# A change to a kernel

A Trainium2 kernel in Tile. Each change is traced through the code before it is run; then its result is given, and at the end why.

## The inputs

From the reference program:

~~~python
D_MODEL = 1024
BATCH = 1
SEQ = 512
DEPTH = 1
ROPE_THETA = 500000.0
EPS = 1e-6
Q_BLOCK = 128
NEG = -1e30
MLA_HEADS = 8
MLA_NOPE = 64
MLA_ROPE = 32
MLA_QK = MLA_NOPE + MLA_ROPE
MLA_V = 64
MLA_Q_LORA = 768
MLA_KV_LORA = 256
NSA_HEADS = 8
NSA_KV_GROUPS = 2
NSA_REP = NSA_HEADS // NSA_KV_GROUPS
NSA_HEAD = 64
NSA_ROT = NSA_HEAD // 4
CMP_LEN = 32
CMP_STRIDE = 16
CMP_HIDDEN = 256
SEL_LEN = 64
SEL_TOP = 8
SEL_Q_BLOCK = 64
WINDOW = 256
N_NSA_BRANCH = 3
FORCE_BONUS = 1e4
KV_W = NSA_KV_GROUPS * NSA_HEAD
N_BRANCH = 2
D_FF = -(-8 * D_MODEL // (3 * 256)) * 256
N_MOD = 6
IN_SIZES = (MLA_Q_LORA, MLA_KV_LORA, MLA_ROPE, NSA_HEADS * NSA_HEAD,
            KV_W, KV_W, KV_W, KV_W, KV_W, KV_W,
            NSA_HEADS * N_NSA_BRANCH, D_MODEL, D_MODEL)
D_IN = sum(IN_SIZES)
DEPTH_2 = 2
HEAD_DIM = 64
N_HEADS = D_MODEL // HEAD_DIM
N_HEADS_A = N_HEADS // 4
N_HEADS_B = N_HEADS // 4
N_HEADS_C = N_HEADS - N_HEADS_A - N_HEADS_B
WIDTH_A = N_HEADS_A * HEAD_DIM
def setup_inputs(seed=0):
    out = dict(first_inputs(seed))
    for name, value in second_inputs(seed + 1).items():
        if name != "x":
            out[name + "_2"] = value
    return out
def setup_inputs(seed=0):
    import zlib
    import numpy as np
    out = dict(_drawn_inputs(seed))
    spreads = {}
    factors = {'norm1_gain': 8.0,
     'mla_q_a_gain': 8.0,
     'mla_kv_a_gain': 8.0,
     'mla_q_gain': 8.0,
     'mla_k_gain': 8.0,
     'nsa_q_gain': 8.0,
     'nsa_kc_gain': 8.0,
     'nsa_ks_gain': 8.0,
     'nsa_kw_gain': 8.0,
     'cmp_pos_k': 8.0,
     'cmp_w1_k': 3.048,
     'cmp_w2_k': 3.172,
     'cmp_pos_v': 4.097,
     'norm2_gain': 7.092,
     'g_mix_2': 2.992,
     'lambda_k1_2': 4.108,
     'lambda_q2_2': 2.84,
     'g_diff_2': 42.848,
     'g_ffn_2': 7.945,
     'conv_b_2': 15.498,
     'g_final_2': 22.924}
    for name, (base, spread) in spreads.items():
        noise = np.random.default_rng([zlib.crc32(name.encode()), seed]).standard_normal(out[name].shape)
        drawn = base * np.exp(spread * noise) if base else spread * noise
        out[name] = __import__('jax').numpy.asarray(drawn.astype(out[name].dtype))
    for name, factor in factors.items():
        out[name] = (out[name] * factor).astype(out[name].dtype)
    return out
~~~

## The kernel

This version passes the check below. Parts that the changes do not touch are left out, as marked.

~~~python
import math
from contextlib import ExitStack
import concourse.bass as bass
import concourse.tile as tile
from concourse import mybir
from concourse._compat import with_exitstack
F32 = mybir.dt.float32
F32R = mybir.dt.float32r
I32 = mybir.dt.int32
AF = mybir.ActivationFunctionType
OP = mybir.AluOpType
AX = mybir.AxisListType
PSUM = bass.MemoryType.PSUM
S = 512
D = 1024
KD = D // 128
NB = S // 128
# ... lines 18 to 21 left out
INV = [
# ... lines 23 to 30 left out
C2 = 0.03125
C3 = math.floor((TWO_PI - C1 - C2) * 2.0 ** 20) / 2.0 ** 20
C4 = TWO_PI - C1 - C2 - C3
# ... lines 34 to 62 stand in the diff
RB = (0.24, 0.1, 0.1)
AT1 = (0, 6, 6, 6)
NA = (20, 25)
# ... lines 66 to 68 left out
WOUT = ("C", "AB")
@with_exitstack
def blocks_kernel(ctx: ExitStack, tc: tile.TileContext, A, out):
    nc = tc.nc
    V, SC, G, PE = nc.vector, nc.scalar, nc.gpsimd, nc.tensor
    cp = ctx.enter_context(tc.tile_pool(name="const", bufs=1))
    rp = ctx.enter_context(tc.tile_pool(name="raw", bufs=RAWS))
    wp = ctx.enter_context(tc.tile_pool(name="wsp", bufs=4))
    up = ctx.enter_context(tc.tile_pool(name="u", bufs=US))
    sp = ctx.enter_context(tc.tile_pool(name="small", bufs=12))
    pp = ctx.enter_context(tc.tile_pool(name="psum", bufs=2, space=PSUM))
    def U(shape=(128, 512), dt=F32, name="u"):
        return up.tile(list(shape), dt, name=name, tag="u")
    def SM(shape, name="sm"):
        w = 1
        for d in shape[1:]:
            w *= d
        if w <= 48:
            return sp.tile(list(shape), F32, name=name, tag="sm", bufs=16)
        return sp.tile(list(shape), F32, name=name, tag="sl", bufs=4)
    def PS(tag, shape=(128, 512), bufs=2):
        return pp.tile(list(shape), F32, name="ps_" + tag, tag=tag, bufs=bufs)
    def PD(shape=(128, 512)):
        return PS("d", shape, 2)
    def mm(o, l, r, start, stop):
        PE.matmul(o, lhsT=l, rhs=r, start=start, stop=stop)
    def tr(o, i):
        n = i.shape[0]
        PE.transpose(o, i, ident[:n, :n])
# ... lines 98 to 100 left out
    def f32(ap):
        return ap.bitcast(F32)
    def flat(t):
        return t.rearrange("p a b -> p (a b)")
    def raw_load(src, r0, nk, c0, n):
        t = rp.tile([128, nk, n], F32, name="raw", tag="raw")
        nc.sync.dma_start(
            out=t, in_=src[r0:r0 + 128 * nk, c0:c0 + n].rearrange("(k p) n -> p k n", p=128)
        )
        return t
# ... lines 111 to 114 left out
    def split(raw, eng=None, ins=None):
        if eng is None:
            eng = {"V": V, "G": G}[turn["pattern"][turn["i"] % len(turn["pattern"])]]
            turn["i"] += 1
        hi = wp.tile(list(raw.shape), F32R, name="whi", tag="whi")
        lo = wp.tile(list(raw.shape), F32R, name="wlo", tag="wlo")
        with ExitStack() as after:
            for i in gate:
                after.enter_context(tc.issue_after(i))
            a = SC.copy(hi, raw)
            b = eng.tensor_tensor(lo, raw, f32(hi), op=OP.subtract)
        if ins is not None:
            ins[:] = [a, b]
        return hi, lo
    def fm_weights(src, nk, c0, ncols, r0=0):
        for c in range(c0, c0 + ncols, 256):
            n = min(256, c0 + ncols - c)
            step = 1024 // n
            tiles = [[] for _ in range(n // 128)]
            for k0 in range(0, nk, step):
                k = min(step, nk - k0)
                hi, lo = split(raw_load(src, r0 + 128 * k0, k, c, n))
                for i in range(k):
                    for q in range(n // 128):
                        cs = slice(128 * q, 128 * q + 128)
# ... lines 140 to 142 left out
    def fm_start(parts, nk, X, nh=1):
        ps = [[PS(t, bufs=n) for t, n in (("d", 2), ("s", 3))] for _ in parts]
        ws = {}
# ... lines 146 to 162 left out
    def fm_product(src, nk, c0, ncols, X, evac, r0=0, m0=0):
        for m, tiles in fm_weights(src, nk, c0 + 128 * m0, ncols - 128 * m0, r0):
            m += m0
            ps = PD()
            n = len(tiles)
            for j, (k, hi, lo) in enumerate(tiles):
                xh, xl = X[k]
                mm(ps, hi, xh, j == 0, False)
                mm(ps, hi, xl, False, False)
                mm(ps, lo, xh, False, j == n - 1)
                yield 0.64
            evac(m, ps)
    def fm_halves(src, nk, c0, X, evac, r0=0):
        ws = [t for _, t in fm_weights(src, nk, c0, 256, r0)]
# ... lines 177 to 187 left out
    def tm_product(src, nk, cols, X, evac):
        n = sum(w for _, w in cols)
        step = min(nk, 1024 // n)
        parts = []
        def load(k0):
            k = min(step, nk - k0)
            raw = rp.tile([128, k, n], F32, name="raw", tag="raw")
            o = 0
            for c0, w in cols:
                nc.sync.dma_start(
                    out=raw[:, :, o:o + w],
                    in_=src[128 * k0:128 * (k0 + k), c0:c0 + w].rearrange("(k p) n -> p k n", p=128),
                )
                o += w
            parts.append(split(raw))
        for b in range(NB):
            ps = PD((128, n))
            for k in range(nk):
                xh, xl = X[k]
                xh, xl = xh[:, 128 * b:128 * b + 128], xl[:, 128 * b:128 * b + 128]
                while len(parts) * step < min(nk, k + AHEAD * step):
                    load(len(parts) * step)
                hi, lo = (t[:, k % step] for t in parts[k // step])
                mm(ps, xh, hi, k == 0, False)
                mm(ps, xh, lo, False, False)
                mm(ps, xl, hi, False, k == nk - 1)
                yield 0.00125 * n
            evac(b, ps)
    def run(*gens):
        for g in gens:
            for _ in g:
                pass
    def chain(*gens):
        for g in gens:
            yield from g
# ... lines 223 to 239 left out
    def after(gen, n, key):
        for i, c in enumerate(gen):
            if i == n:
                yield from mark(key)
            yield c
# ... lines 245 to 247 left out
    def merge(main, filler, ratio, finish=True):
# ... lines 249 to 251 left out
        def step():
# ... lines 253 to 281 left out
    def split_act(src_ap, shape=(128, 512), scale=None, name="x"):
        hi = U(shape, F32R, name + "h")
        lo = U(shape, F32R, name + "l")
# ... lines 285 to 289 left out
            last["lo"] = V.scalar_tensor_tensor(lo, src_ap, scale, f32(hi), op0=OP.mult, op1=OP.subtract)
# ... lines 291 to 293 left out
    G.affine_select(out=ident, in_=ident, pattern=[[-1, 128]], compare_op=OP.is_equal, fill=0.0,
                    base=0, channel_multiplier=1)
    ones = cp.tile([128, 1], F32, name="ones")
    V.memset(ones, 1.0)
    hsel = cp.tile([128, 2], F32, name="hsel")
# ... lines 299 to 301 left out
    mhalf = cp.tile([128, 64], F32, name="mhalf")
    V.memset(mhalf, -0.5)
    start = ExitStack()
    start.enter_context(tc.manual_schedule())
    ji = U((128, 512), I32, "ji")
# ... lines 307 to 342 stand in the diff
    V.tensor_scalar(maskC, jf, 0.0, BIG, op0=OP.is_gt, op1=OP.mult)
# ... lines 344 to 358 stand in the diff
        for d in dst.shape[1:]:
            w *= d
        m = mhalf[:, :w]
        if len(dst.shape) == 3:
            m = m.rearrange("p (a b) -> p a b", b=dst.shape[2])
        return G.tensor_tensor(dst, dst, m[:dst.shape[0]], op=OP.pow)
    cT = cp.tile([128, 8], F32, name="cT")
    c_in = vcols("c", 0, 8)
    SC.activation(cT, c_in, AF.Exp, scale=-1.0)
# ... lines 368 to 543 stand in the diff
        a = U((128, 9, 16), F32, "ang")
        V.tensor_tensor(a, posf[:, :, None].to_broadcast([128, 9, 16]),
                        invt[:, None, :].to_broadcast([128, 9, 16]), op=OP.mult)
# ... lines 547 to 552 left out
        q = U((128, 9, 16), F32, "angq")
        V.tensor_scalar(q, a, math.pi / 2, None, op0=OP.add)
        V.tensor_scalar(k, q, PI_F, -TWO_PI, op0=OP.is_gt, op1=OP.mult)
# ... lines 556 to 635 stand in the diff
    dump("h", H[0][0].bitcast(F32))
    late = ExitStack()
    for eng in ENDS:
        late.enter_context(tc.issue_after(eng))
# ... lines 640 to 642 left out
    def ev_cq(m, ps):
        a = sqa[0] if m < 6 else sqa[1]
        if m in (0, 6):
            SC.activation(a, ps, AF.Square)
        else:
            t = U(name="sq")
            SC.activation(t, ps, AF.Square)
            G.tensor_tensor(a, a, t, op=OP.add)
        CQ.append(split_act(ps, scale=vcol("q_a", m) if m < 6 else vcol("kv_a", m - 6), name="cq"))
    for m, ps in enumerate(d1p):
        ev_cq(m, ps)
    ENDS.append(last["lo"].ins)
    late.close()
    groups = adas(AG[0])
    run(blend(fm_product(w_in, KD, 768, 256, H, lambda m, ps: ev_cq(6 + m, ps)), groups, RB[0], False))
    gate.clear()
# ... lines 659 to 670 stand in the diff
        s = cp.tile([128, nb, 2, half], F32, name="s" + name)
        cv = cos[:, b0:b0 + nb, :].rearrange("p b (h s) -> p b h s", s=st)[:, :, :, 0]
        sv = sin[:, b0:b0 + nb, :].rearrange("p b (h s) -> p b h s", s=st)[:, :, :, 0]
        V.tensor_copy(c[:, :, 0], cv)
        V.tensor_copy(c[:, :, 1], cv)
# ... lines 676 to 699 left out
    def rope(eng, v, tab, b, half, n, p=128):
# ... lines 701 to 713 left out
        eng.tensor_tensor(a, x, cb, op=OP.mult)
        eng.tensor_tensor(r[:, :, 0:half], x[:, :, half:2 * half], s0, op=OP.mult)
        eng.tensor_tensor(r[:, :, half:2 * half], x[:, :, 0:half], s1, op=OP.mult)
        eng.tensor_tensor(x, a, r, op=OP.add)
    maskK = cp.tile([128, 4, 32], F32, name="maskK")
    V.tensor_copy(maskK, ki)
    V.tensor_scalar(maskK, maskK, 0.0, BIG, op0=OP.is_gt, op1=OP.mult)
# ... lines 721 to 728 left out
    V.tensor_reduce(ls, lt, axis=AX.X, op=OP.add)
    SC.activation(ls, ls, AF.Exp)
    V.tensor_tensor(lam, ls[:, 0], ls[:, 1], op=OP.subtract)
# ... lines 732 to 737 left out
    for a, n in zip(sqa, (768, 256)):
        ps = PS("t", (128, 4))
        for b in range(NB):
            mm(ps[:, b:b + 1], a[:, 128 * b:128 * b + 128], ones, True, True)
        r = cp.tile([128, 4], F32, name="rsa%d" % n)
# ... lines 743 to 749 stand in the diff
    gts = cp.tile([128, 4, 24], F32, name="gts")
    def vsplit(dst, src, scale=None):
        hi, lo = dst[:, :, 0:64], dst[:, :, 64:128]
        if scale is None:
            SC.copy(hi, src)
            V.tensor_tensor(lo, src, f32(hi), op=OP.subtract)
        else:
            SC.activation(hi, src, AF.Copy, scale=scale)
            V.scalar_tensor_tensor(lo, src, scale, f32(hi), op0=OP.mult, op1=OP.subtract)
    def ev0(b, ps):
        NQ.append(U((128, 8, 64), F32, "nq"))
        SC.copy(kpe[:, b], ps[:, 0:32])
# ... lines 762 to 774 stand in the diff
        SC.copy(NK[b][:, 2:4], ps[:, 128:256].rearrange("p (h d) -> p h d", d=64))
        vsplit(VSW[b][:, 2:4], ps[:, 256:384].rearrange("p (h d) -> p h d", d=64))
        SC.activation(gts[:, b], ps[:, 384:408], AF.Exp, scale=-1.0)
    def to_fm(src, w, o=0):
        ps = PS("t")
        for b in range(NB):
            tr(ps[:w, 128 * b:128 * b + 128], src[b][:, o:o + w])
        return ps[:w]
    def key0(kind, q):
        return max(0, q - 2) if kind == "win" else 0
    def scores(passes, mask, scale, kind, res, gate=None, tok=None):
        mn = SM((128, 4))
        den = SM((128, 4))
        r = SM((128, 4))
# ... lines 789 to 795 left out
        def qk(q):
            if q >= 2:
                tiles[q] = PS("s", bufs=3)
            k0 = key0(kind, q)
# ... lines 800 to 804 left out
        def softmax(q):
# ... lines 806 to 810 left out
            SC.activation(P[q], P[q], AF.Exp, scale=-1.0 if tok is None else tok[1][:, q:q + 1],
                          bias=mn[:, q:q + 1], accum_out=den[:, q:q + 1])
# ... lines 813 to 831 left out
                {"V": V, "G": G}[NORM[q]].tensor_scalar(P[q], P[q], r[:, q:q + 1], None, op0=OP.mult)
    def apply_v(P, kind, po, vf, start, stop):
        spans = [(kb, kb, min(NB, kb + 3) if kind == "win" else NB) for kb in range(NB)]
        groups = [[spans[0]], [spans[1], spans[3]], [spans[2]]]
        pend = []
        for gi, gr in enumerate(groups):
# ... lines 838 to 846 left out
            if o <= 256:
                both = U((128, 2, o), F32R, "pt")
                hi, lo = both[:, 0], both[:, 1]
            else:
                hi = U((128, o), F32R, "pth")
                lo = U((128, o), F32R, "ptl")
# ... lines 853 to 859 left out
        for i, (q0, w, hi, lo, kb) in enumerate(pend):
# ... lines 861 to 898 left out
    V.tensor_tensor(kps, kpe, kpe, op=OP.mult)
    V.tensor_reduce(ssp, kps, axis=AX.X, op=OP.add)
# ... lines 901 to 910 left out
    def mla_q(hg):
# ... lines 912 to 922 left out
    def mla_k(hg):
# ... lines 924 to 943 left out
    def mla_unit(hg, h, pair, ratio):
# ... lines 945 to 953 left out
        def first():
            rate[0] = ratio
            qh, ql = st.pop("q")
            kh, kl = st.pop("k")
            st["P"] = []
            yield from scores([(qh, kh), (qh, kl), (ql, kh)], maskC, 1.0, "full", st["P"],
                              tok=(rq[hg][:, :, h], rqn[hg][:, :, h]))
            normalise(*st["P"][0])
# ... lines 962 to 967 left out
    run(mla_k(0), mla_q(0))
    rsq = [SM((128, 2, 8)) for _ in range(2)]
    def nsa_prep():
        rsk = SM((128, 4, 4))
        for b in range(NB):
            t = U((128, 4, 64), F32, "sq")
            SC.activation(t, NK[b], AF.Square)
            V.tensor_reduce(rsk[:, b], t, axis=AX.X, op=OP.add)
            yield 0.4
        rsqrt_cols(rsk, rsk, 64)
        V.tensor_scalar(gts, gts, 1.0, None, op0=OP.add)
        V.reciprocal(gts, gts)
        yield 3.0
        for b in range(NB):
# ... lines 982 to 988 stand in the diff
                t = U((128, 8, 64), F32, "sq")
                SC.activation(t, NQ[2 * i + j], AF.Square)
                V.tensor_reduce(rsq[i][:, j], t, axis=AX.X, op=OP.add)
# ... lines 992 to 1002 stand in the diff
            G.tensor_tensor(NQ[b], NQ[b], rsq[b // 2][:, b % 2, :, None].to_broadcast([128, 8, 64]), op=OP.mult)
            rope(G, NQ[b], T16q, b, 8, 8)
# ... lines 1005 to 1021 stand in the diff
                for lp in range(2):
                    G.tensor_tensor(T[64 * lp:64 * lp + 64, :, g],
                                    cv[64 * g:64 * g + 64, :, jh:jh + 31, lp],
                                    pv_[64 * g:64 * g + 64, jh, :, lp, None].to_broadcast([64, 8, 31]),
                                    op=OP.add)
                yield 0.5
            CT[i].append(split_act(T, (128, 8, 2, 31), name="T"))
            yield 0.5
    CH = []
    def cmp_hidden(i):
        w1 = A[("cmp_w1_k", "cmp_w1_v")[i]][0]
        ph = PD((128, 256))
        for jh, (th, tl) in enumerate(CT[i]):
            for q in range(2):
                wh, wl = split(raw_load(w1, 1024 * jh + 512 * q, 4, 0, 256))
# ... lines 1037 to 1049 left out
        SC.dma_start(out=t, in_=w.rearrange("(k p) n -> p k n", p=128))
# ... lines 1051 to 1053 left out
        for _ in range(2):
# ... lines 1055 to 1058 left out
    def cmp_end():
        cmp_tiles()
        w2k, w2v = (load_w2(A[n][0]) for n in ("cmp_w2_k", "cmp_w2_v"))
        def turn(t):
            p2 = PS("t", (128, 2, 62))
# ... lines 1064 to 1066 left out
        p2 = turn(CH[0])
        h1 = SM((128, 2, 62))
        SC.activation(h1, p2, AF.Copy, scale=0.5)
        yield 1.0
        p2 = turn(CH[1])
# ... lines 1072 to 1110 left out
        res = []
        for src, name in ((kh, "ka"), (kl, "kl")):
# ... lines 1113 to 1127 left out
    def stack_q(src, o, scale=None):
# ... lines 1129 to 1146 left out
    def nsa_units(g):
# ... lines 1148 to 1191 left out
        def unit(r_, br, hd):
# ... lines 1193 to 1195 left out
            def first():
                rate[0] = RU[4 * g + r_]
                qa = heads[r_]
                ka, kl = (KS_, KW_)[br - 1][g]
                st["P"] = []
                yield from scores([(qa, ka), (qa, kl)], (maskC, maskW)[br - 1], SC8, kind,
                                  st["P"], gv[:, :, h, br])
                normalise(*st["P"][0])
# ... lines 1204 to 1224 left out
    def gate_product(i, m0=0, n=KD):
# ... lines 1226 to 1229 left out
        yield from fm_product(w_in, KD, (2360, 3384)[i], 128 * n, H, ev, m0=m0)
    M1 = [None] * KD
    def y_product(i, wo, O):
# ... lines 1233 to 1238 left out
        if i == 0:
            yield from fm_product(wo, 4, 0, 1024, O, ev)
        else:
            yield from fm_start([(wo, 0, 0, ev), (wo, 256, 0, lambda m, ps: ev(m + 2, ps))], 4, O)
# ... lines 1243 to 1265 stand in the diff
                blend(gate_product(0, 0, GH), chain(nsa_prep(), nsa_keys(), mark("nsa")), 1.0),
                cmp_hidden(0), cmp_hidden(1), blend(gate_product(0, GH), chain(cmp_end(), mark("cmp")), RC),
                blend(chain(need("om4"), y_product(0, A["w_o_mla"][0], OM), gate_product(1)),
                      adas(AG[1]), RB[1]), load_x()), rate)
    run(y_product(1, A["w_o_nsa"][0], ON))
    gth = cp.tile([128, 8], F32, name="gth")
    V.tensor_scalar(gth, mod[:, 16:24], 0.5, None, op0=OP.mult)
    def sq_acc(acc, m, src, th=slice(0, S)):
        if m == 0:
            acc += [U(name="acc"), U(name="sql")]
        t = acc[0] if m == 0 else acc[1] if m == KD - 1 else U(name="sq")
        SC.activation(t[:, th], src, AF.Square)
        if 0 < m < KD - 1:
            G.tensor_tensor(acc[0][:, th], acc[0][:, th], t[:, th], op=OP.add)
    def rstd_half(acc, h, r):
        ps = PS("o", (128, 2), 1)
# ... lines 1282 to 1288 left out
        ps = PS("t", (128, 4))
# ... lines 1290 to 1299 left out
        ps = PS("t")
# ... lines 1301 to 1309 left out
    acc = []
    def ev_out(m, ps, th=slice(0, S)):
# ... lines 1312 to 1316 left out
        fm_product(wo, KD, 0, 768, M1, ev_out, m0=4))
    g2 = cp.tile([128, 8], F32, name="g2")
    V.scalar_tensor_tensor(g2, mod[:, 32:40], 1.0, vcols("norm2_gain", 0, 8),
                           op0=OP.add, op1=OP.mult)
    H = []
    def norm2(h, acc):
# ... lines 1323 to 1328 left out
        for k in range(KD):
            if h == 0:
                H.append((U(dt=F32R, name="hh"), U(dt=F32R, name="hl")))
            hi, lo = (t[:, th] for t in H[k])
# ... lines 1333 to 1344 left out
        G.iota(ji, pattern=[[1, 512]], base=-384, channel_multiplier=-1)
# ... lines 1346 to 1355 left out
        V.tensor_scalar(mt, mf, 0.0, BIG, op0=OP.is_equal, op1=OP.mult)
        V.tensor_tensor(maskD, maskC, mt, op=OP.add)
# ... lines 1358 to 1360 left out
    NH = 2
    lo_engine(LO[1])
    HF = KF // NH
    acc1, acc = acc, []
    XS = []
# ... lines 1366 to 1376 left out
    for part in range(NH):
# ... lines 1378 to 1405 left out
    for l in range(2):
# ... lines 1407 to 1411 left out
        H = XS
# ... lines 1413 to 1417 left out
        QUADS = {
# ... lines 1419 to 1460 left out
            V.scalar_tensor_tensor(of, of, vcol("g_diff", l), pb, op0=OP.mult, op1=OP.mult)
# ... lines 1462 to 1485 left out
            def first():
                rate[0] = R2["A"]
                ops = st.pop("ops")
                st["P"] = []
                for c in range(2):
                    yield from scores([ops[c]], maskC, 1.0, "full", st["P"])
                (P0, r0), (P1, r1) = st["P"]
                V.tensor_scalar(r1, r1, lam[:, l:l + 1], None, op0=OP.mult)
                normalise(P0, r0, ND)
                for q in range(NB):
                    V.scalar_tensor_tensor(P0[q], P1[q], r1[:, q:q + 1], P0[q], op0=OP.mult, op1=OP.add)
# ... lines 1497 to 1517 left out
            def first():
                rate[0] = ratio
                stk = pair["q"][hh]
                ka, kl = pair["k"][hh]
                st["P"] = []
                yield from scores([(stk, ka), (stk, kl)], mask, SC8, "full", st["P"])
                normalise(*st["P"][0])
# ... lines 1525 to 1564 left out
        acc = []
        XS = [None] * KD
# ... lines 1567 to 1570 left out
        ks = sorted(QUADS[nm][7] + pr for nm in ORDER if nm not in "".join(WOUT) for pr in range(2))
# ... lines 1572 to 1581 left out
        rows = scale_rows(acc)
        H = XS
        acc = []
        XS = []
        lo_engine(LO[3])
        def conv(ps, j):
# ... lines 1588 to 1595 left out
        for part in range(NH):
# ... lines 1597 to 1629 left out
            cols = 768 if part == NH - 1 and l == 1 else 1024
            run(fm_product(A["w_down_2"][l], HF, 0, cols, F, upd, r0=128 * HF * part))
        dump("xin%d" % (l + 1), X[0])
    def final(h):
        r = SM((128, 2))
        yield from rstd_half(acc, h, r)
        for b in range(2):
            o = 256 * h + 128 * b
            for i in range(2):
                ps = PD() if h and not b else PS("t")
                for k in range(4):
                    tr(ps[:, 128 * k:128 * k + 128], X[4 * i + k][:, o:o + 128])
                t = U(name="outt")
                if i == 0:
                    SC.activation(t, ps, AF.Copy, scale=r[:, b:b + 1])
                else:
                    V.tensor_scalar(t, ps, r[:, b:b + 1], None, op0=OP.mult)
                nc.sync.dma_start(out=out[0, o:o + 128, 512 * i:512 * i + 512], in_=t)
# ... lines 1648 to 1668 stand in the diff
    with tile.TileContext(nc) as tc:
        blocks_kernel(tc, aps, out)
    r = run_bass_kernel_spmd(nc, [arrays], core_ids=[0])
    return r.results[0]["out_0"]
~~~

## The check

Each version is built for the chip and then run in the instruction-level simulator with its race detector on. The run must end, and the outputs must be finite and agree with the reference within bounds. A version can fail by a data race, a semaphore race, a deadlock, NaN or inf, wrong values, a read of memory that it has not written, or a refusal by the build. The simulator fills memory that was never written with NaN and refuses most reads of bytes that still belong to an earlier tile. Tile gives a tile its slot at its first write; tiles of one tag take their slots in the order in which the code first writes them, while other ready work may be reordered; a deadlock over slots is found when the kernel is built. The race detector takes semaphore waits and drains, with what follows from them, as order. Queue order serves between TensorE's matmuls and transposes, except in the row-tile case below; on another engine it does not order a compute instruction's write after an earlier compute instruction's read, whatever the distance. It also counts as data races, when nothing orders them, two engines on one PSUM bank and 32-partition quadrant, reads included; two matmuls from different row tiles of one tiling mode into one bank and quadrant; and two Pool instructions in which different Q7 cores both read or both write the same 16 partitions, the cores being counted from each operand's start partition. A wait on an engine's compute instruction covers its earlier compute instructions. Most reads of SBUF or PSUM bytes last written under another tensor's name are refused, padding included.

## Change 1, to the kernel above

~~~diff
--- before.py
+++ after.py
@@ -34,29 +34,23 @@
 PI_F = 3.1415925
 DUMP = None
 RAWS = 4
-US = 67
+US = 66
 RM = (2.2,) * 8
 RN = 1.65
 RC = 1.55
 GH = 5
 RU = (1.6, 1.6, 1.6, 1.6, 1.6, 1.6, 1.6, 1.4)
 LO = ("V", "V", "V", "V")
-ADA = ()
-AU = 1
 NORM = "VVVV"
 ND = "VVVV"
 R2 = dict(A=2.6, B=1.7, C=2.5, D=1.7)
 AHEAD = 2
-AQ = 2
-XT, MS = 1, 3
-ANG = 3
+ANG = 5
 WO1 = (3, 2, 0, 1)
 WO2 = (3, 1, 0, 2)
 LAG1 = (0, 1, 3, 3)
 LAG2 = (0, 1, 2, 3)
 WV = (1, 1, 1, 1)
-XA = 1
-AR = 3
 ORDER = "CABD"
 DW = 5
 AG = ((4, 5, 6), (7, 8, 9), (10, 11))
@@ -307,36 +301,27 @@
     G.iota(ji, pattern=[[1, 512]], base=-384, channel_multiplier=-1)
     ki = U((128, 4, 32), I32, "ki")
     G.iota(ki, pattern=[[-128, 4], [16, 32]], base=31, channel_multiplier=-1)
-    xtm = []
-    for b in range(NB):
-        t = [U(name="xtm") for _ in range(2)]
-        for i in range(2):
-            nc.sync.dma_start(out=t[i], in_=A["x"][0, 128 * b:128 * b + 128, 512 * i:512 * i + 512])
-        xtm.append(t)
+    cols0 = cp.tile([128, 64], F32, name="cols0")
+    SC.dma_start(out=cols0, in_=A["cols0"])
+    xk = []
+    for k in range(KD):
+        xk.append(U(name="xk"))
+        (SC if k % 2 else nc.sync).dma_start(out=xk[k], in_=A["xT"][128 * k:128 * k + 128])
+    cols1 = cp.tile([128, 63], F32, name="cols1")
     col = {}
-    def load_vectors(eng, name, rows):
-        vec = cp.tile([128, 128], F32, name=name)
-        if name == "vb":
-            V.memset(vec, 1.0)
+    for t, rows in ((cols0, (("c", 8), ("ada_b", 48), ("norm1_gain", 8))),
+                    (cols1, (("q_a", 6), ("kv_a", 2), ("norm2_gain", 8), ("g_mix", 16), ("g_ffn", 16),
+                             ("g_diff", 2), ("g_final", 8), ("mla_q", 1), ("mla_k", 1), ("nsa_q", 1),
+                             ("nsa_ks", 1), ("nsa_kw", 1)))):
         o = 0
-        for nm, ap, n in rows:
-            if nm == "g_diff":
-                for i in range(2):
-                    eng.dma_start(out=vec[o:o + 2, 64 * i:64 * i + 64], in_=ap)
-            elif isinstance(ap, list):
-                for c, part in ap:
-                    eng.dma_start(out=vec[o:o + 1, c:c + part.shape[1]], in_=part)
-            else:
-                eng.dma_start(out=vec[o:o + n, :], in_=ap.rearrange("(r c) -> r c", c=128))
-            col[nm] = (name, o)
+        for nm, n in rows:
+            col[nm] = (t, o)
             o += n
-        return name, vec, o
-    def turn_vectors(name, vec, o):
-        psv = PS("t")
-        tr(psv[:, :o], vec[:o])
-        vT = cp.tile([128, o], F32, name=name + "T")
-        V.tensor_copy(vT, psv[:, :o])
-        vT_of[name] = vT
+    def vcols(nm, i, n):
+        t, o = col[nm]
+        return t[:, o + i:o + i + n]
+    def vcol(nm, i):
+        return vcols(nm, i, 1)
     jf = U((128, 512), F32, "jf")
     V.tensor_copy(jf, ji)
     maskC = cp.tile([128, 512], F32, name="maskC")
@@ -344,15 +329,6 @@
     maskW = cp.tile([128, 384], F32, name="maskW")
     V.tensor_scalar(maskW, jf[:, 128:512], -256.0, BIG, op0=OP.is_le, op1=OP.mult)
     V.tensor_tensor(maskW, maskW, maskC[:, 128:512], op=OP.add)
-    vT_of = {}
-    def vcols(nm, i, n):
-        name, o = col[nm]
-        return vT_of[name][:, o + i:o + i + n]
-    def vcol(nm, i):
-        return vcols(nm, i, 1)
-    va = load_vectors(SC, "va", [("c", A["c"][0], 8), ("ada_b", A["ada_b"][0], 48),
-                             ("norm1_gain", A["norm1_gain"][0], 8)])
-    turn_vectors(*va)
     def rsqrt_cols(dst, src, n, d=1):
         V.tensor_scalar(dst, src, d / n, d * EPS, op0=OP.mult, op1=OP.add)
         w = 1
@@ -368,176 +344,107 @@
     V.tensor_scalar(cT, cT, 1.0, None, op0=OP.add)
     V.reciprocal(cT, cT)
     V.tensor_tensor(cT, cT, c_in, op=OP.mult)
+    scb = cp.tile([128, D], F32, name="scb")
+    for i in range(2):
+        ps = PS("t")
+        for j in range(4):
+            tr(ps[:, 128 * j:128 * j + 128], cT[:, 4 * i + j:4 * i + j + 1].to_broadcast([128, 128]))
+        if i:
+            V.tensor_copy(scb[:, 512:], ps)
+        else:
+            SC.copy(scb[:, :512], ps)
     mod = cp.tile([128, 48], F32, name="mod")
-    def ada_out(g, ps):
-        V.tensor_tensor(mod[:, 4 * g:4 * g + 4], ps, vcols("ada_b", 4 * g, 4), op=OP.add)
-    def ada_sums(ws, pool=False, n=512):
-        acc = U(name="acc")[:, :n]
-        for k in range(KD):
-            w = ws[k] if isinstance(ws, list) else ws(k)
-            if k == 0:
-                (G if pool else V).tensor_scalar(acc, w, cT[:, 0:1], None, op0=OP.mult)
-            elif pool:
-                G.tensor_scalar(w, w, cT[:, k:k + 1], None, op0=OP.mult)
-                G.tensor_tensor(acc, acc, w, op=OP.add)
-            else:
-                V.scalar_tensor_tensor(acc, w, cT[:, k:k + 1], acc, op0=OP.mult, op1=OP.add)
-            if k == KD - 1:
-                ada_acc[id(ws)] = acc
-            yield 0.25
-    ada_acc = {}
-    def col_sums(dst, acc, n):
-        ps = PS("t", (128, n, 128))
-        for i in range(n):
-            tr(ps[:, i], acc[:, 128 * i:128 * i + 128])
-        V.tensor_reduce(dst, ps, axis=AX.X, op=OP.add)
-    def ada_end(g, ws):
-        sums = SM((128, 4))
-        col_sums(sums, ada_acc.pop(id(ws)), 4)
-        ada_out(g, sums)
-    def ada(g):
-        raws = {}
-        def w(k):
-            if AU:
-                t = U(name="aw")
-                nc.sync.dma_start(out=t, in_=A["ada_w"][0][128 * k:128 * k + 128, 512 * g:512 * g + 512])
-                return t
-            if k % 2 == 0:
-                raws[0] = raw_load(A["ada_w"][0], 128 * k, 2, 512 * g, 512)
-            return raws[0][:, k % 2]
-        yield from ada_sums(w, g in ADA)
-        ada_last.append((g, w))
-        yield 0.0
-    ada_last = []
+    macc = cp.tile([128, 2, 48], F32, name="macc")
+    def ada_part(w, m, h):
+        V.tensor_tensor_reduce(w, w, scb[:, 512 * h:512 * h + 512], 1.0, 0.0, OP.mult, OP.add, macc[:, h, m:m + 1])
     def adas(groups):
-        if not groups:
-            return
         for g in groups:
-            for i, c in enumerate(ada(g)):
-                yield c
-                if i == 4 and ada_last:
-                    ada_end(*ada_last.pop())
-        ada_end(*ada_last.pop())
-        yield 0.0
+            for m in range(4 * g, 4 * g + 4):
+                for h in range(2):
+                    w = U(name="aw")
+                    nc.sync.dma_start(out=w, in_=A["ada_wT"][128 * m:128 * m + 128, 512 * h:512 * h + 512])
+                    ada_part(w, m, h)
+                    yield 0.25
+            ms = mod[:, 4 * g:4 * g + 4]
+            V.tensor_tensor(ms, macc[:, 0, 4 * g:4 * g + 4], macc[:, 1, 4 * g:4 * g + 4], op=OP.add)
+            V.tensor_tensor(ms, ms, vcols("ada_b", 4 * g, 4), op=OP.add)
+            yield 0.0
     w_in = A["w_in"][0]
-    ada_sc = A["ada_w"][0].rearrange("k (a n) -> k a n", n=D)
-    CH1 = ((0, 2), (2, 2), (4, 2), (6, 2))
-    def mod1_load(c):
-        k0, n = CH1[c]
-        res = []
-        step = 2 // n
-        for k in range(0, KD, step):
-            t = U((128, step, 2, 128 * n), name="aw")
-            for i in range(step):
-                nc.sync.dma_start(out=t[:, i], in_=ada_sc[128 * (k + i):128 * (k + i) + 128, 0:2,
-                                                          128 * k0:128 * (k0 + n)])
-                res.append(flat(t[:, i]))
-        return res
-    aw, d1w = [], {}
-    def d1_load(c):
-        aw.append(mod1_load(c))
-        d1w["a", c] = raw_load(w_in, 256 * c, 2, 0, 512)
-        if c in (0, 2):
-            d1w["b", c // 2] = raw_load(w_in, 512 * (c // 2), 4, 512, 256)
-    d1_load(0)
-    d1_load(1)
-    d1_load(2)
-    def bcast(src, reps, n):
-        return bass.AP(tensor=src.tensor, offset=src.offset,
-                       ap=[[0, 128]] + ([[0, reps]] if reps > 1 else []) + [[1, n]])
+    d1a, d1w = {}, {}
+    def d1_load(k):
+        d1a[k] = []
+        for i in range(2):
+            t = rp.tile([128, D], F32, name="aw", tag="raw")
+            m = KD * i + k
+            nc.sync.dma_start(out=t, in_=A["ada_wT"][128 * m:128 * m + 128])
+            d1a[k].append(t)
+    def d1_weights(k):
+        t = U(name="wa")
+        nc.sync.dma_start(out=t, in_=w_in[128 * k:128 * k + 128, 0:512])
+        if k % 2 == 0:
+            d1w["b", k // 2] = U((128, 2, 256), F32, "wb")
+            nc.sync.dma_start(out=d1w["b", k // 2],
+                              in_=w_in[128 * k:128 * k + 256, 512:768].rearrange("(k p) n -> p k n", p=128))
+        d1w[k] = (t, d1w["b", k // 2][:, k % 2])
+    for k in range(2):
+        d1_load(k)
+        d1_weights(k)
     gq = cp.tile([128, 96], F32, name="gq")
     gk = cp.tile([128, 96], F32, name="gk")
     gn = cp.tile([128, 4, 64], F32, name="gn")
-    def load_gains():
-        G.dma_start(out=gq, in_=bcast(A["mla_q_gain"], 1, 96))
-        G.dma_start(out=gk, in_=bcast(A["mla_k_gain"], 1, 96))
-        for i, nm in enumerate(("nsa_q_gain", "nsa_ks_gain", "nsa_kw_gain", "nsa_kc_gain")):
-            G.dma_start(out=gn[:, i, :], in_=bcast(A[nm], 1, 64))
-    lamv = cp.tile([128, 4, 2, 32], F32, name="lamv")
+    lamv = U((128, 4, 2, 32), F32, "lamv")
+    cvT = cp.tile([128, 2, 4, 44], F32, name="cvT")
+    posT = U((128, 2, 32), F32, "posT")
     posi = cp.tile([128, 9], I32, name="posi")
     invt = cp.tile([128, 16], F32, name="invt")
-    def load_positions():
-        G.memset(posi, 0)
-        G.dma_start(out=posi[:, 0:4], in_=A["positions"][0].rearrange("(b p) -> p b", p=128),
-                     allow_slow_non_contiguous=True)
-        G.dma_start(out=posi[:, 4:8], in_=A["positions_2"][0].rearrange("(b p) -> p b", p=128),
-                     allow_slow_non_contiguous=True)
-        pc31 = A["positions"][0]
-        for g in range(2):
-            G.dma_start(out=posi[31 * g:31 * g + 31, 8:9],
-                         in_=bass.AP(tensor=pc31.tensor, offset=pc31.offset + 31, ap=[[16, 31], [1, 1]]),
-                         allow_slow_non_contiguous=True)
-        for j in range(16):
-            G.memset(invt[:, j:j + 1], INV[j])
-    def load_lam():
-        for i, nm in enumerate(("lambda_q1_2", "lambda_q2_2", "lambda_k1_2", "lambda_k2_2")):
-            G.dma_start(out=lamv[:, i].rearrange("p a b -> p (a b)"), in_=bcast(A[nm], 1, 64))
-    convs = []
-    def load_conv():
-        for l in range(2):
-            cts = [U((88, 128), F32, "cv") for _ in range(2)]
-            G.dma_start(out=cts[0], in_=A["conv_w_2"][l, 0:2].rearrange("w (m c) -> (w m) c", c=128))
-            G.dma_start(out=cts[1][0:44], in_=A["conv_w_2"][l, 2].rearrange("(m c) -> m c", c=128))
-            G.dma_start(out=cts[1][44:88], in_=A["conv_b_2"][l].rearrange("(m c) -> m c", c=128))
-            convs.append(cts)
-    ss = SM((128, 4, 2))
+    for j in range(16):
+        G.memset(invt[:, j:j + 1], INV[j])
+    def load_small():
+        nc.sync.dma_start(out=posi, in_=A["posi"])
+        nc.sync.dma_start(out=cols1, in_=A["cols1"])
+    def load_late():
+        for t, nm in ((gq, "mla_q_gains"), (gk, "mla_k_gains"), (flat(gn), "nsa_gains"),
+                      (lamv.rearrange("p a b c -> p (a b c)"), "lambdas"),
+                      (cvT.rearrange("p a b c -> p (a b c)"), "conv"), (flat(posT), "cmp_pos")):
+            nc.sync.dma_start(out=t, in_=A[nm])
+    ps = PS("t", (128, 4))
+    for k in range(KD):
+        sq = U(name="sq")
+        if k % 2:
+            V.tensor_tensor(sq, xk[k], xk[k], op=OP.mult)
+        else:
+            SC.activation(sq, xk[k], AF.Square)
+        for b in range(NB):
+            mm(ps[:, b:b + 1], sq[:, 128 * b:128 * b + 128], ones, k == 0 and b == 0, k == KD - 1 and b == NB - 1)
+    rs1 = SM((128, 4))
+    rsqrt_cols(rs1, ps, D)
+    rb1 = PS("t")
     for b in range(NB):
-        for i in range(2):
-            junk = U(name="junk")
-            if i == 0:
-                SC.activation(junk, xtm[b][i], AF.Square, accum_out=ss[:, b, i:i + 1])
-            else:
-                V.tensor_tensor_reduce(junk, xtm[b][i], xtm[b][i], 1.0, 0.0, OP.mult, OP.add,
-                                       ss[:, b, i:i + 1])
-    ss1 = SM((128, 4))
-    V.tensor_tensor(ss1, ss[:, :, 0], ss[:, :, 1], op=OP.add)
-    rs1 = SM((128, 4))
-    rsqrt_cols(rs1, ss1, D)
-    xn = []
-    def x_hat(q):
-        i, o = q // 2, 256 * (q % 2)
-        for b in range(NB):
-            x = xtm[b][i][:, o:o + 256]
-            if q == 0 and b >= 2:
-                V.tensor_scalar(x, x, rs1[:, b:b + 1], None, op0=OP.mult)
-            else:
-                SC.activation(x, x, AF.Copy, scale=rs1[:, b:b + 1])
-    def x_turn(k):
-        ps = PS("t")
-        c = 128 * (k % 4)
-        for b in range(NB):
-            tr(ps[:, 128 * b:128 * b + 128], xtm[b][k // 4][:, c:c + 128])
-        t = U(name="xn")
-        SC.copy(t, ps)
-        xn.append(t)
+        tr(rb1[:, 128 * b:128 * b + 128], rs1[:, b:b + 1].to_broadcast([128, 128]))
     g1 = cp.tile([128, 8], F32, name="g1")
     mod_sc = mod[:, 0:16].rearrange("p (a m) -> p a m", a=2)
+    macc_sc = macc[:, 0, 0:16].rearrange("p (a m) -> p a m", a=2)
     bias_sc = vcols("ada_b", 0, 16).rearrange("p (a m) -> p a m", a=2)
-    mod1 = []
-    def mod1_sum(c):
-        acc = ada_acc.pop(id(aw[c]))
-        n = CH1[c][1]
-        ps = PS("t", (128, 2, n))
-        for i in range(2 * n):
-            mm(ps[:, i // n, i % n:i % n + 1], acc[:, 128 * i:128 * i + 128], ones, True, True)
-        mod1.append(ps)
-    def mod1_end(c):
-        k, n = CH1[c]
-        V.tensor_tensor(mod_sc[:, :, k:k + n], mod1[c], bias_sc[:, :, k:k + n], op=OP.add)
-        V.scalar_tensor_tensor(g1[:, k:k + n], mod[:, 8 + k:8 + k + n], 1.0, vcols("norm1_gain", k, n),
+    def mod1_part(k, i):
+        t = d1a[k][i]
+        V.tensor_tensor_reduce(t, t, scb, 1.0, 0.0, OP.mult, OP.add, macc[:, 0, KD * i + k:KD * i + k + 1])
+    def mod1_end(k):
+        V.tensor_tensor(mod_sc[:, :, k], macc_sc[:, :, k], bias_sc[:, :, k], op=OP.add)
+        V.scalar_tensor_tensor(g1[:, k:k + 1], mod[:, 8 + k:9 + k], 1.0, vcol("norm1_gain", k),
                                op0=OP.add, op1=OP.mult)
+    def x_hat(k):
+        V.tensor_tensor(xk[k], xk[k], rb1, op=OP.mult)
+    def w_split(k):
+        hi = wp.tile([128, 768], F32R, name="whi", tag="whi")
+        lo = wp.tile([128, 768], F32R, name="wlo", tag="wlo")
+        for t, cs in zip(d1w[k], (slice(0, 512), slice(512, 768))):
+            a = SC.copy(hi[:, cs], t)
+            b = G.tensor_tensor(lo[:, cs], t, f32(hi[:, cs]), op=OP.subtract)
+        last_w[:] = [a, b]
+        return hi, lo
     H = []
     d1p = [PS(t, bufs=n) for t, n in (("d", 2), ("d", 2), ("s", 3), ("s", 3), ("s", 3), ("o", 1))]
     last_w = []
-    sums = {}
-    def mod1_step(q, n):
-        if q not in sums:
-            sums[q] = ada_sums(aw[q], n=256 * CH1[q][1])
-        if n:
-            for _ in range(n):
-                next(sums[q])
-        else:
-            run(sums[q])
     def angles():
         posf = cp.tile([128, 9], F32, name="posf")
         V.tensor_copy(posf, posi)
@@ -556,80 +463,46 @@
         V.tensor_tensor(q, q, k, op=OP.add)
         V.tensor_scalar(q, q, PI_F, -PI_F, op0=OP.min, op1=OP.max)
         return a, q
-    mod1_step(0, 2)
+    mod1_part(0, 0)
     x_hat(0)
-    x_turn(0)
-    x_turn(1)
-    mod1_step(0, 0)
-    wa = split(d1w["a", 0], G)
-    mod1_sum(0)
-    mod1_step(1, AQ)
-    for c, (k0, n) in enumerate(CH1):
-        more = c + 1 < len(CH1)
-        mod1_end(c)
-        ks = range(k0, k0 + n)
-        for k in ks:
-            hi = U(dt=F32R, name="hh")
-            SC.activation(hi, xn[k], AF.Identity, scale=g1[:, k:k + 1], bias=mod[:, k:k + 1])
-            H.append((hi, U(dt=F32R, name="hl")))
-        for k in ks:
-            last_h = SC.activation(xn[k], xn[k], AF.Identity, scale=g1[:, k:k + 1], bias=mod[:, k:k + 1])
-        if more and AR:
-            mod1_step(c + 1, AR)
-        for k in ks:
-            last_v = V.tensor_tensor(H[k][1], xn[k], f32(H[k][0]), op=OP.subtract)
-        if c == 0:
-            wb = split(d1w["b", 0], G)
-            load_positions()
+    mod1_part(0, 1)
+    w = w_split(0)
+    for k in range(KD):
+        mod1_end(k)
+        more = k + 1 < KD
+        hi = U(dt=F32R, name="hh")
+        lo = U(dt=F32R, name="hl")
+        SC.activation(hi, xk[k], AF.Identity, scale=g1[:, k:k + 1], bias=mod[:, k:k + 1])
+        last_h = SC.activation(xk[k], xk[k], AF.Identity, scale=g1[:, k:k + 1], bias=mod[:, k:k + 1])
+        H.append((hi, lo))
         if more:
-            x_hat(c + 1)
-            mod1_step(c + 1, 0)
-        if c == 0:
-            d1_load(3)
-        if c == 1:
-            load_gains()
-            load_lam()
-            vb = load_vectors(nc.sync, "vb", [("q_a", A["mla_q_a_gain"][0], 6), ("kv_a", A["mla_kv_a_gain"][0], 2),
-                                     ("norm2_gain", A["norm2_gain"][0], 8),
-                                     ("g_mix", A["g_mix_2"].rearrange("l n -> (l n)"), 16),
-                                     ("g_ffn", A["g_ffn_2"].rearrange("l n -> (l n)"), 16),
-                                     ("g_diff", A["g_diff_2"], 2),
-                                     ("g_final", A["g_final_2"], 8),
-                                     ("mla_q", [(0, A["mla_q_gain"][:, 0:64])], 1),
-                                     ("mla_k", [(0, A["mla_k_gain"][:, 0:64])], 1)]
-                              + [(nm, [(c, A[nm + "_gain"][:, 16:64]) for c in (16, 80)], 1)
-                                 for nm in ("nsa_q", "nsa_ks", "nsa_kw")])
-        if c == ANG:
+            mod1_part(k + 1, 0)
+        last_v = V.tensor_tensor(lo, xk[k], f32(hi), op=OP.subtract)
+        if k + 2 < KD:
+            d1_load(k + 2)
+            d1_weights(k + 2)
+        if k == 3:
+            load_small()
+        if k + 2 == KD:
+            load_late()
+        if more:
+            x_hat(k + 1)
+            mod1_part(k + 1, 1)
+        if k == ANG:
             angs = angles()
-        def first(m, ks):
-            w, o = (wa, 128 * m) if m < 4 else (wb, 128 * m - 512)
-            ws = [[t[:, k % (2 if m < 4 else 4), o:o + 128] for t in w] for k in ks]
-            for k, (wh, wl) in zip(ks, ws):
-                mm(d1p[m], wh, H[k][0], k == 0, False)
-                mm(d1p[m], wl, H[k][0], False, False)
-            for k, (wh, wl) in zip(ks, ws):
-                mm(d1p[m], wh, H[k][1], False, k == KD - 1)
+        wh, wl = w
+        if more:
+            w = w_split(k + 1)
         for m in range(6):
-            first(m, ks)
-            if more and m == XT:
-                for k in range(2 * c + 2, 2 * c + 4):
-                    x_turn(k)
-            if not more and m == 1:
-                turn_vectors(*vb)
-            if more and m == MS:
-                mod1_sum(c + 1)
-                if c + 2 < len(CH1):
-                    mod1_step(c + 2, AQ)
-        if more:
-            wa = split(d1w["a", c + 1], G, last_w)
-        if c == 1:
-            load_conv()
-            wb = split(d1w["b", 1], G)
-        if c == ANG:
-            sin = U((128, 9, 16), F32, "sin")
-            cos = U((128, 9, 16), F32, "cos")
-            SC.activation(sin, angs[0], AF.Sin)
-            SC.activation(cos, angs[1], AF.Sin)
+            cs = slice(128 * m, 128 * m + 128)
+            mm(d1p[m], wh[:, cs], hi, k == 0, False)
+            mm(d1p[m], wl[:, cs], hi, False, False)
+        for m in range(6):
+            mm(d1p[m], wh[:, 128 * m:128 * m + 128], lo, False, k == KD - 1)
+    sin = U((128, 9, 16), F32, "sin")
+    cos = U((128, 9, 16), F32, "cos")
+    SC.activation(sin, angs[0], AF.Sin)
+    SC.activation(cos, angs[1], AF.Sin)
     start.close()
     gate[:] = [last_h.ins, last_v.ins]
     ENDS = [last_v.ins] + [i.ins for i in last_w]
@@ -659,12 +532,6 @@
     late = ExitStack()
     for eng in ENDS:
         late.enter_context(tc.issue_after(eng))
-    cvT = cp.tile([128, 2, 4, 44], F32, name="cvT")
-    for l in range(2):
-        for hf, ct in enumerate(convs[l]):
-            pc = PS("t")
-            tr(pc[:, :88], ct)
-            V.tensor_copy(cvT[:, l, 2 * hf:2 * hf + 2, :].rearrange("p a b -> p (a b)"), pc[:, :88])
     def rope_tables(name, b0, nb, half):
         st = 16 // half
         c = cp.tile([128, nb, 2, half], F32, name="c" + name)
@@ -743,7 +610,7 @@
         rsqrt_cols(r, ps, n)
         rsa.append(r)
     kpe = cp.tile([128, 4, 32], F32, name="kpe")
-    NQ, NK, KCV, VSW = [], [], [], []
+    NQ, NK, VSW = [], [], []
     def pairs(lst, name):
         t = U((128, 2, 256), F32, name)
         lst += [t[:, 0], t[:, 1]]
@@ -762,13 +629,15 @@
         V.tensor_copy(NQ[b][:, 0:6], ps[:, 32:416].rearrange("p (h d) -> p h d", d=64))
     def ev1(b, ps):
         if b % 2 == 0:
-            pairs(KCV, "kcv")
             pairs(NK, "nk")
             for i in (-2, -1):
                 NK[i] = NK[i].rearrange("p (h d) -> p h d", d=64)
         SC.copy(NQ[b][:, 6:8], ps[:, 0:128].rearrange("p (h d) -> p h d", d=64))
-        SC.copy(KCV[b], ps[:, 128:384])
-        V.tensor_copy(NK[b][:, 0:2], ps[:, 384:512].rearrange("p (h d) -> p h d", d=64))
+        V.tensor_copy(NK[b][:, 0:2], ps[:, 128:256].rearrange("p (h d) -> p h d", d=64))
+    KCV = []
+    def ev_kcv(m, ps):
+        KCV.append(U(name="kcv"))
+        SC.copy(KCV[m], ps)
     def ev2(b, ps):
         VSW.append(U((128, 4, 128), F32R, "vsw"))
         vsplit(VSW[b][:, 0:2], ps[:, 0:128].rearrange("p (h d) -> p h d", d=64))
@@ -982,7 +851,6 @@
             G.tensor_tensor(NK[b], NK[b], rsk[:, b, :, None].to_broadcast([128, 4, 64]), op=OP.mult)
             rope(G, NK[b], T16k, b, 8, 4)
             yield 2.0
-    pts = []
     def nsa_norm_q():
         for i in range(2):
             for j in range(2):
@@ -992,11 +860,6 @@
                 yield 0.6
             rsqrt_cols(rsq[i], rsq[i], 64)
             yield 0.6
-        for i in range(2):
-            pt = SM((32, 128))
-            for j in range(2):
-                SC.dma_start(out=pt[:, 64 * j:64 * j + 64], in_=A[("cmp_pos_k", "cmp_pos_v")[i]][0])
-            pts.append(pt)
     def nsa_prep_q():
         yield 3.0
         for b in range(NB):
@@ -1005,17 +868,8 @@
             yield 0.6
     CT = [[], []]
     def cmp_prep(i):
-        pt = pts[i]
-        pps = PS("t")
-        tr(pps[:, :32], pt)
-        posT = SM((128, 32))
-        V.tensor_copy(posT, pps[:, :32])
-        cps = to_fm(KCV, 128, 128 * i)
-        cT_ = U(name="cT_")
-        SC.copy(cT_, cps)
-        yield 1.0
-        cv = cT_.rearrange("p (n j q) -> p j n q", j=8, q=2)
-        pv_ = posT.rearrange("p (l j q) -> p l j q", l=2, q=2)
+        cv = KCV[i].rearrange("p (n j q) -> p j n q", j=8, q=2)
+        pv_ = posT[:, i].rearrange("p (l j q) -> p l j q", l=2, q=2)
         for jh in range(2):
             T = U((128, 8, 2, 31), F32, "T")
             for g in range(2):
@@ -1243,23 +1097,14 @@
             yield from fm_product(wo, 4, 0, 1024, O, ev, m0=4)
     X = []
     def load_x():
-        for i in range(2):
-            ts = []
-            for b in range(2 * i, 2 * i + 2):
-                t = rp.tile([128, D], F32, name="xtm", tag="raw")
-                nc.sync.dma_start(out=t, in_=A["x"][0, 128 * b:128 * b + 128, :])
-                ts.append(t)
-            for k in range(KD):
-                if i == 0:
-                    X.append(U(name="X"))
-                ps = PS("t", (128, 256))
-                for b in range(2):
-                    tr(ps[:, 128 * b:128 * b + 128], ts[b][:, 128 * k:128 * k + 128])
-                SC.copy(X[k][:, 256 * i:256 * i + 256], ps)
-                yield 0.6
+        for k in range(KD):
+            X.append(U(name="X"))
+            nc.sync.dma_start(out=X[k], in_=A["xT"][128 * k:128 * k + 128])
+            yield 0.1
     units += nsa_units(0) + nsa_units(1)
     merge(pipeline(units, WO1, LAG1),
-          chain(after(tm_product(w_in, KD, [(1440, 512)], H, ev1), 6, "mla0"),
+          chain(after(tm_product(w_in, KD, [(1440, 128), (1824, 128)], H, ev1), 6, "mla0"),
+                fm_product(w_in, KD, 1568, 256, H, ev_kcv),
                 blend(chain(mla_k(1), mla_q(1)), nsa_norm_q(), 0.3),
                 blend(after(tm_product(w_in, KD, [(1952, 408)], H, ev2), 8, "mla1"),
                       chain(nsa_prep_q(), cmp_prep(0), cmp_prep(1)), 0.9),
@@ -1648,21 +1493,52 @@
                 yield 0.0
     run(beside(fm_halves(A["w_down_2"][1], HF, 768, F, lambda q, th, ps: upd(6 + q, ps, th), 128 * HF),
                final(0), FA), final(1))
-_INS = ["x", "c", "positions", "ada_w", "ada_b", "norm1_gain", "w_in", "mla_q_a_gain", "mla_w_q_b",
-        "mla_kv_a_gain", "mla_w_kv_b", "mla_q_gain", "mla_k_gain", "nsa_q_gain", "nsa_kc_gain",
-        "nsa_ks_gain", "nsa_kw_gain", "cmp_pos_k", "cmp_w1_k", "cmp_w2_k", "cmp_pos_v", "cmp_w1_v",
-        "cmp_w2_v", "w_o_mla", "w_o_nsa", "w_out", "norm2_gain", "ffn_w_gate", "ffn_w_up",
-        "ffn_w_down", "positions_2", "g_mix_2", "w_in_2", "w_out_2", "lambda_q1_2", "lambda_k1_2",
-        "lambda_q2_2", "lambda_k2_2", "g_diff_2", "g_ffn_2", "w_up_2", "conv_w_2", "conv_b_2",
-        "w_down_2", "g_final_2"]
+_INS = ["w_in", "mla_w_q_b", "mla_w_kv_b", "cmp_w1_k", "cmp_w2_k", "cmp_w1_v", "cmp_w2_v", "w_o_mla",
+        "w_o_nsa", "w_out", "ffn_w_gate", "ffn_w_up", "ffn_w_down", "w_in_2", "w_out_2", "w_up_2", "w_down_2"]
+def layout(inputs):
+    import numpy as np
+    def cols(a):
+        return np.asarray(a).reshape(-1, 128).T
+    def rows(*names):
+        return np.tile(np.concatenate([np.asarray(inputs[n]).reshape(-1) for n in names]), (128, 1))
+    def padded(nm, parts):
+        a = np.ones((128, 1), np.float32)
+        g = np.asarray(inputs[nm]).reshape(-1)
+        for at, i, j in parts:
+            a[at:at + j - i, 0] = g[i:j]
+        return a
+    res = {nm: inputs[nm] for nm in _INS}
+    res["xT"] = np.asarray(inputs["x"])[0].T
+    res["ada_wT"] = np.asarray(inputs["ada_w"])[0].T
+    res["cols0"] = np.concatenate([cols(inputs[n]) for n in ("c", "ada_b", "norm1_gain")], 1)
+    res["cols1"] = np.concatenate(
+        [cols(inputs[n]) for n in ("mla_q_a_gain", "mla_kv_a_gain", "norm2_gain", "g_mix_2", "g_ffn_2")]
+        + [np.tile(np.asarray(inputs["g_diff_2"]).T, (2, 1)), cols(inputs["g_final_2"])]
+        + [padded(n, [(0, 0, 64)]) for n in ("mla_q_gain", "mla_k_gain")]
+        + [padded(n, [(16, 16, 64), (80, 16, 64)]) for n in ("nsa_q_gain", "nsa_ks_gain", "nsa_kw_gain")], 1)
+    p1, p2 = (np.asarray(inputs[n])[0] for n in ("positions", "positions_2"))
+    posi = np.zeros((128, 9), p1.dtype)
+    posi[:, 0:4] = p1.reshape(NB, 128).T
+    posi[:, 4:8] = p2.reshape(NB, 128).T
+    posi[0:62, 8] = np.tile(p1[31::16], 2)
+    res["posi"] = posi
+    res["mla_q_gains"] = rows("mla_q_gain")
+    res["mla_k_gains"] = rows("mla_k_gain")
+    res["nsa_gains"] = rows("nsa_q_gain", "nsa_ks_gain", "nsa_kw_gain", "nsa_kc_gain")
+    res["lambdas"] = rows("lambda_q1_2", "lambda_q2_2", "lambda_k1_2", "lambda_k2_2")
+    taps = np.concatenate([np.asarray(inputs["conv_w_2"]), np.asarray(inputs["conv_b_2"])[:, None]], 1)
+    res["conv"] = taps.reshape(2, 4, 44, 128).transpose(3, 0, 1, 2).reshape(128, -1)
+    res["cmp_pos"] = np.concatenate([np.tile(np.asarray(inputs[n])[0].T, (2, 1))
+                                     for n in ("cmp_pos_k", "cmp_pos_v")], 1)
+    return res
 def kernel(**inputs):
     import numpy as np
     import concourse.bacc as bacc
     from concourse.bass_utils import run_bass_kernel_spmd
     nc = bacc.Bacc("TRN2", target_bir_lowering=False, num_devices=1)
     arrays, aps = {}, {}
-    for name in _INS:
-        a = np.ascontiguousarray(inputs[name])
+    for name, a in layout(inputs).items():
+        a = np.ascontiguousarray(a)
         arrays["in_" + name] = a
         aps[name] = nc.dram_tensor("in_" + name, a.shape, mybir.dt.from_np(a.dtype), kind="ExternalInput").ap()
     out = nc.dram_tensor("out_0", (1, S, D), F32, kind="ExternalOutput").ap()
~~~

### Trace

1. The hunks in order.
- Constants: `US` 67→66 (tag "u"), `ANG` 3→5; unused knobs dropped.
- Start: `xtm` and `load_vectors` give way to `cols0`, `cols1` and `xk[0..7]` (tag "u", SP and ACT DMA queues).
- The old `vcols` and `va` go.
- New `scb` [128,1024] from PE transposes in PSUM tag "t"; `macc` [128,2,48]; `adas` on `ada_wT`; `d1_load` (tag "raw", [128,1024]); `d1_weights` (tag "u"); `load_small`, `load_late`; sum of squares in PSUM "t"; `rb1` in "t"; `w_split` ("whi"/"wlo", [128,768]).
- First-product loop per k into `d1p[0..5]`; `sin`, `cos` after it.
- On-chip `cvT` build removed.
- `KCV` now from `ev_kcv`; `ev1` narrowed to 256 columns.
- `pts` removed; `cmp_prep` reads `KCV[i]`, `posT[:, i]`.
- `load_x` loads `xT`; new `fm_product(w_in, KD, 1568, 256, ...)`.
- Host `layout`.

2. `cols0`: c 8 + ada_b 48 + norm1 8 = 64. `cols1`: 6+2+8+16+16+2+8+5 = 63, in the order of `layout`. `g_diff_2.T` [64,2] tiled gives [128,2], as the two old DMAs did. `padded` puts ones outside 0:64 or 16:64/80:128, matching the old `V.memset(vec, 1.0)`. `cols1` is loaded at k == 3 and first read in `ev_cq`, after the loop.

3. `scb`: `tr(ps[:, 128*j:...], cT[:, c:c+1].to_broadcast([128,128]))`. Input in[p,f] = cT[p,c], so out[f,p] = cT[p,c], and `scb[q, 128c+p]` = silu(c)[128c+p]. Is a step-0 free dimension legal as a transpose input? Dim 0 still steps one partition; the Trainium skill does not say whether PE takes step 0 here. This stays an open build risk. The two `ps` tiles are separate banks, one read by SC, one by V, so no bank is shared.

4. `adas`: row 128m+p of `ada_wT` is column 128m+p of `ada_w`; times `scb` half h and reduced gives `macc[p,h,m]`. For g=4, m=16..19; for g=11, m=44..47. `AG` covers g 4..11, and both halves are written before the sum. `mod1_part` writes `macc[:,0,8i+k]` over all 1024 columns, and `mod1_end` reads only `macc[:,0,0:16]`; `macc[:,1,0:16]` is never read. The argument order of `tensor_tensor_reduce` is unchanged; its output now overlays `in0` exactly, element for element.

5. Sum of squares: `mm(ps[:, b:b+1], sq[...], ones, k == 0 and b == 0, ...)`. Four column groups share one bank. At k=0, b=0 the start flag clears the bank's bits on all four quadrants (M=128). At k=0, b=1..3 the bits are clear, so these overwrite. At k=1..7 each adds. The Trainium skill, "PSUM — Partial Sum Buffer", gives this as a working idiom: the flag only on the first matmul issued, disjoint columns. Matmuls complete in program order, so the sum is right. `rsqrt_cols` reads PSUM on V and runs `pow` on G in SBUF only.

6. PSUM banks: "d" 2 + "s" 3 + "o" 1 + "t" 2 = 8. In "t": scb ps0, ps1, sums, `rb1`. Sums takes ps0's slot, `rb1` takes ps1's, both released by their copies. `rb1` lives until `x_hat(7)`; the loop asks for no further "t" tile, since `angles` uses "u". `x_hat` has one PSUM input, read by V alone. No cycle forms.

7. Tag "raw", 4 slots. `d1_load(0)`, `d1_load(1)` fill all four. `mod1_part(0,0)`, `(0,1)` free two before `d1_load(2)` at k=0. At k=1, `d1_load(3)` needs `d1a[1]`, whose second reader `mod1_part(1,1)` stands at the end of k=0. At k=5, `d1_load(7)` reuses `d1a[5]`'s slots. Does the SP queue block on something behind it? The readers need `scb`, `cols0`, `xk` and `rb1`, all fed by DMAs written earlier. The chain runs forward.

8. Weights. `d1w["b", k//2]` covers rows 128k..128k+255, slice `k % 2`; k=7 uses ("b",3)[:,1], rows 896..1023. `w_split(k+1)` reads `d1w[k+1]`, loaded at k−1. `wh, wl = w` is taken before `w` is replaced. Two of four "whi" slots are live; [128,768] is below the existing 1024-element size. `d1p[m]` starts at k=0 and stops on the `lo` pass at k=7, each in its own bank. `SC.copy` to float32r and `G.tensor_tensor` on SBUF have the operand kinds of `split`, all 128 partitions from 0.

9. Order per k: `x_hat(k)` scales `xk[k]` before both activations; `hi` is read from it, then the in-place affine, then `lo = xk − hi`. `mod1_end(k)` follows both parts: (k,0) and (k,1) are issued in trip k−1. `angles()` at k=5 reads `posi`, loaded at k=3. `positions[31::16]` has 31 entries, tiled to 62, the rest zero. `lamv`, `posT`, `cvT`, gains get their DMA at k=6, before every printed reader.

10. `conv`: old `cvT[p,l,a,m]` = tap a at 128m+p, taps 0,1,2 then bias; `reshape(2,4,44,128).transpose(3,0,1,2)` gives the same. `lambdas` keeps q1, q2, k1, k2 with 64 each = 256. `cmp_pos`: [128, 2×32], `posT[:, i]` as before.

11. Columns of `w_in`: q starts at 1056, so 1440:1568 is heads 6,7; kc 1568, vc 1696, ks 1824. `tm_product` gets n=256, step 4, two parts; `ps[:,0:128]` is q, `ps[:,128:256]` is ks, as `ev1` reads. `fm_product` yields m=0 (kc), m=1 (vc) feature-major [128,512], equal to the old `cT_`. It precedes `cmp_prep` in the chain. The removed `yield 1.0` and the smaller yields shift the interleave; "mla0" is marked at i=6 in both. `merge`, `need` and `mark` are left out.

12. Tag "u" pressure, 66 slots, one fewer. `KCV` held two tiles before (`pairs` at b=0,2) and two now; `cT_` transients go. `lamv` moves into "u" but is released by the `lam` computation soon after the start. `posT` is new and lives from k=6 until `cmp_prep(1)`: one extra slot over that stretch, with one slot less. `KCV` is born later and `load_x` takes X tiles faster (0.1 per tile), at the end of the chain. The old cmp stage held `cT_` beside `KCV`, which offsets `posT` there. The peak cannot be counted, as the attention units are left out. During the start, 8 `xk`, up to 16 `H`, a few `sq`, `wa`, `wb`, `ji`, `ki`, `jf` stay near 40.

13. SBUF per partition. Removed: one "u" slot 2048, `va`/`vb` 1024, `lamv` 1024, transposed vectors about 512, and 64 from each of the 16 "sm" slots, whose largest tile was the old `posT`, 1024: 5632 bytes. Added: `scb` 4096, `macc` 384, `cols0`/`cols1` about 512: 4992. The footprint shrinks by about 640 bytes; the full total cannot be formed from the printed lines.

14. Forecast. No printed line gives a certain fault. The open risks, in order of being met, are build-time: a refusal of the step-0 transpose input, then a slot deadlock on "u" at 66. Each is only possible, and `US` and `lamv` appear sized to pay for `scb`. The riskiest new access is the four-column accumulation in one bank, closed by `k == 0 and b == 0`. The version is expected to pass.

Verdict before the run: it passes the check (chance of passing: 62 in 100).

### Result

The version passed the check. It also gave the right result on a Trainium2 chip.

## Why change 1 passed

A near version read memory that it had not written, or went out of bounds:

~~~text
RuntimeError: Attempt to read data for sbuf tensor posi_156 (id: 42) accessed memory that's uninitialized
~~~

From that version to this one:

~~~diff
--- before.py
+++ after.py
@@ -482,6 +482,7 @@
             d1_load(k + 2)
             d1_weights(k + 2)
-        elif k + 2 == KD:
+        if k == 3:
             load_small()
+        if k + 2 == KD:
             load_late()
         if more:
~~~

The exposed place is `posi`. The change replaces `load_positions()` with one DMA in `load_small()`, and it recounts the loop per `k`, with `ANG = 5`. The only printed reader of `posi` is `V.tensor_copy(posf, posi)` in `angles()`, called under `if k == ANG:`. In the earlier kernel `load_positions()` stood at `c == 0` and `angles()` at `c == 3`, which protected this read.

Here `if k == 3: load_small()` keeps it right: the DMA is written two trips before the copy, so the copy has a producer to wait on. The DMA fills all 128 × 9 entries, because `layout` builds `posi` from `np.zeros((128, 9), ...)`.

The near version had `load_small()` under `elif k + 2 == KD:`, which holds only at k = 6. `angles()` at k = 5 then came one trip before any write. The message names `posi_156` as uninitialized; it does not name the reader, which is likely that copy.

The rule comes from the code order and the message: the first write of a tile such as `posi` must precede its first read in the code, and most reads of unwritten bytes are refused. `load_late()` can stay at k = 6, since no printed line reads its tiles inside the loop. The near version on a chip: not run.

The trace in hindsight. Step 9 decided the case: "`angles()` at k=5 reads `posi`, loaded at k=3" is the order that the near version breaks. Step 14 ranked the four-column accumulation as the riskiest access and left `posi` unnamed.

Step 12 rested on left-out lines for the peak of tag "u" and the release of `lamv`, and "near 40" was an estimate. Step 11 left `merge`, `need` and `mark` unseen, and step 13 could form no total.

The build settles the space and the 66 slots. The step-0 transpose input of step 3 was accepted, and the chip run gave the right result with it.

To carry over. When a change moves loads into a loop or renumbers its trips, write down for each tile the trip of its first write and the trip of its first read, and evaluate each `if`/`elif` condition and each constant such as `ANG` with real numbers.
